# A change to a kernel

A Trainium2 kernel in raw Bass. Each change is traced through the code before it is run; then its result is given, and at the end why.

## The inputs

From the reference program:

~~~python
D_MODEL = 1024
BATCH = 1
SEQ = 256
DEPTH = 2
N_MIXERS = 3
NORM_EPS = 1e-6
ROPE_THETA = 500000.0
NEG_INF = -1e30
POS_OFFSET_MAX = 4096
DILATED_PAIRS = ((128, 1), (512, 4), (2048, 16))
A_GROUPS = len(DILATED_PAIRS)
A_HEAD_DIM = 128
A_HEADS = D_MODEL // A_HEAD_DIM
ROT_DIM = A_HEAD_DIM // 4
B_HEAD_DIM = 64
B_HEADS = D_MODEL // B_HEAD_DIM
B_DECAY_LORA = 64
B_ICLR_LORA = 64
B_GATE_LORA = 128
B_N_MU = 8
B_DECAY_SCALE = math.exp(-0.5)
B_GN_EPS = 64e-5
C_HEADS = D_MODEL // 64
C_Q_LORA = 384
C_KV_LORA = 128
C_NOPE = 64
C_ROPE = ROT_DIM
C_V = 64
Q_BLOCK = 128
D_FF = 2816
N_EXPERTS = 8
TOP_K = 2
D_FF_EXPERT = 3584
kernel_name = "hybrid_dilated_rwkv7_mla_moe_encoder"
~~~

The reference program's inputs, by name, type and shape:

~~~text
x: float32 [1, 256, 1024]
positions: int32 [1, 256]
ln_mix: float32 [2, 1024]
ln_ffn: float32 [2, 1024]
a_wqkv: float32 [1, 1024, 9216]
a_qk_norm: float32 [1, 2, 3, 128]
a_wo: float32 [1, 1024, 1024]
b_mu: float32 [1, 8, 1024]
b_wrkv: float32 [1, 3, 1024, 1024]
b_w0: float32 [1, 2, 1024]
b_w1: float32 [1, 2, 1024, 64]
b_w2: float32 [1, 2, 64, 1024]
b_a0: float32 [1, 2, 1024]
b_a1: float32 [1, 2, 1024, 64]
b_a2: float32 [1, 2, 64, 1024]
b_g1: float32 [1, 1024, 128]
b_g2: float32 [1, 128, 1024]
b_kk: float32 [1, 1024]
b_ka: float32 [1, 1024]
b_rk: float32 [1, 1024]
b_lnx: float32 [1, 2, 1024]
b_wo: float32 [1, 1024, 1024]
c_wa: float32 [0, 1024, 544]
c_qa_norm: float32 [0, 384]
c_kva_norm: float32 [0, 128]
c_wq_b: float32 [0, 384, 1536]
c_wkv_b: float32 [0, 128, 2048]
c_qk_norm: float32 [0, 2, 96]
c_wo: float32 [0, 1024, 1024]
f_w13: float32 [1, 1024, 5632]
f_w2: float32 [1, 2816, 1024]
m_router: float32 [1, 1024, 8]
m_w13: float32 [1, 8, 1024, 7168]
m_w2: float32 [1, 8, 3584, 1024]
~~~

## The kernel

This version passes the check below. Parts that the changes do not touch are left out, as marked.

~~~python
import collections
import math
from contextlib import ExitStack
import numpy as np
import concourse.bass as bass
from concourse import mybir
F32 = mybir.dt.float32
I32 = mybir.dt.int32
ALU = mybir.AluOpType
ACT = mybir.ActivationFunctionType
AX = mybir.AxisListType.X
P = 128
D = 1024
S = 256
T = S // P
# ... lines 16 to 24 left out
EXPERTS = 8
RH = 64
# ... lines 27 to 29 left out
COLS = (slice(0, RH), slice(RH, P))
# ... lines 31 to 54 left out
CAP = 96
OVER = 6
LIGHT = 64
RANK_AT = (0, 4, 1, 5, 2, 6, 3, 7)
IS_LIGHT = tuple(r >= 4 for r in RANK_AT)
ROOM = tuple(LIGHT if a else CAP for a in IS_LIGHT)
RUNS_AT = tuple((2 if a else 3) * (GE // 2) for a in IS_LIGHT)
RUNS0 = tuple(sum(RUNS_AT[:n]) for n in range(EXPERTS + 1))
RESULTS0 = tuple(2 + sum(1 if a and e < EXPERTS - 1 else 2 for e, a in enumerate(IS_LIGHT[:n])) for n in range(EXPERTS + 1))
# ... lines 64 to 69 left out
C_HALF = C_TIE + 64
C_ROW = C_HALF + 2
# ... lines 72 to 75 left out
C_ALL = C_FORCE + EXPERTS
U16, UOFF, L16, LOFF, UI, US, LI, LS = range(8)
def constants():
# ... lines 79 to 81 left out
    where = np.arange(S)
# ... lines 83 to 100 left out
    first, last = (i < P // 2)[:, None].astype(np.float32), (i >= P // 2)[:, None].astype(np.float32)
# ... lines 102 to 122 left out
def build(nc, x_in, xp_in, pos_in, const_in, mask_in, vec_in, rows_in, qk_rows, qk_cols, wqkv, awo, wrkv, w0, w1, w2, a0, a1, a2,
          g1, g2, bwo, fw13, fw2, router, mw13, mw2, out):
    ctx = ExitStack()
    with ctx:
        arena = ctx.enter_context(nc.sbuf_tensor("arena", [P, WORDS], F32))
        ps = ctx.enter_context(nc.psum_tensor("ps", [P, 8, 512], F32))
# ... lines 129 to 146 left out
        const = fixed.take(C_ALL)
# ... lines 148 to 193 left out
        place = m.take(T, EXPERTS + 1)
        place2 = m.take(T, 2 * EXPERTS)
# ... lines 196 to 207 left out
        pick = m.take(2, T, P)
        pickT = m.take(2, T, P)
# ... lines 210 to 213 left out
        yb = m.take(D)
# ... lines 215 to 247 left out
        def hid_block(j, t, i):
            n, h = 4 * j, down_blocks(j)
            rows, n = (hidF[0], n) if n < 16 else (hidF[1], n - 16)
# ... lines 251 to 351 left out
        pick_ok, pickT_ps, pickT_sb, picked_ps, picked_sb = (sem(n) for n in ("pick_ok", "pickT_ps", "pickT_sb", "picked_ps", "picked_sb"))
        up_ps, sge_sb, hide_sb, hidT_sb, down_ps, y_sb, back_ps, back_sb, last_half = (
            sem(n) for n in ("up_ps", "sge_sb", "hide_sb", "hidT_sb", "down_ps", "result_sb", "back_ps", "back_sb", "last_half"))
# ... lines 355 to 450 left out
        filled = [sum(32 if v < MOE0 else 16 for v in range(u + 1) if slot_in_turn[v] == r) for u, r in enumerate(slot_in_turn)]
        before_it = [max((v for v in range(u) if slot_in_turn[v] == r), default=None) for u, r in enumerate(slot_in_turn)]
# ... lines 453 to 462 left out
        def down_quarter(j, i, n):
            h = down_blocks(j)
            return unit(DN0 + j)[:, 0:2 * h * D].rearrange("p (k n) -> p k n", n=D)[:, h * i:h * i + h, 512 * n:512 * n + 512]
        for n, plan in enumerate(plans):
            for kind, g, u in plan:
                if kind == "down":
                    free[u] = (down_ps, n * (GE // 2) + g + 1)
                elif IS_LIGHT[n]:
                    free[u] = (up_ps, RUNS0[n] + g + 1)
                else:
# ... lines 473 to 478 stand in the diff
            return stat[:, 2 + t:3 + t]
        def qk_tile(n, t):
            return n // 9 * 12 + n % 9 // 3 * 4 + n % 3 * 2 + t
        def tile_half(n, t, half):
            if n % 3 < 2:
                return qn[:, n % 3, t].rearrange("p h d -> p (h d)")[:, 256 * half:256 * half + 256]
            return v[:, t, n % 9 // 3, 256 * half:256 * half + 256]
        def piece_home(eng, k):
            t, cols = k // 2, slice(k % 2 * 512, k % 2 * 512 + 512)
            eng.wait_ge(back_sb, RETURNED - 4 + k + 1)
            eng.dma_start(out[t * P:(t + 1) * P, cols], x[:, t, cols]).then_inc(out_done, 16)
        @block.sync
        def _(sp):
# ... lines 492 to 498 left out
            def ff_unit(kind, u, w13, wd, ff, rows=512):
# ... lines 500 to 502 left out
                else:
                    n = rows // P
                    s = unit(u)[:, 0:n * D].rearrange("p (k n) -> p k n", n=D)
                    halves(u, (s[:, 0:n // 2], s[:, n // 2:n]), (wd[:, 0:n // 2], wd[:, n // 2:n]))
            def wait_free(u):
                if u < U_QKV:
                    back = u - RQ_SLOTS
                elif u < U_QKV + R:
# ... lines 511 to 519 left out
            for u in range(U_QKV):
# ... lines 521 to 523 left out
                if u == 6:
                    sp.dma_start(const[:, C_TRI:C_ALL], const_in[:, C_TRI:C_ALL]).then_inc(in_mask, 16)
                    sp.dma_start(amask.rearrange("p t n -> p (t n)"), mask_in).then_inc(in_mask, 16)
                hg, g, kind = u // 9, u % 9 // 3, u % 3
                col = (kind * GROUPS + g) * D + hg * 512
# ... lines 529 to 547 left out
            def lora_params(q):
                c = q * RQ
                for j, (wj, w_bias) in enumerate(((w2[0], w0[0]), (w2[1], w0[1]), (a2[0], a0[0]), (a2[1], a0[1]))):
                    sp.dma_start(par_l[0:LORA, j], wj[:, c:c + RQ]).then_inc(in_par, 16)
                    sp.dma_start(par_l[LORA:LORA + 1, j], w_bias[c:c + RQ].unsqueeze(0)).then_inc(in_par, 16)
            sp.wait_ge(x_done, 4)
            for j, w in enumerate((w1[0], w1[1], a1[0], a1[1])):
# ... lines 555 to 560 left out
            def expert_unit(u, e):
                kind, g, _ = plans[(u - MOE0) // U_EXPERT][(u - MOE0) % U_EXPERT]
                tiled_unit(u, (mw13 if kind == "up" else mw2)[bass.ds(e, 1), g])
# ... lines 564 to 577 left out
            def diagonal_blocks(q):
# ... lines 579 to 581 left out
                for b in range(8):
                    c = slice(b * BLK, (b + 1) * BLK)
# ... lines 584 to 587 left out
                for half, dst in ((slice(0, RH), lin), (slice(RH, P), lin_x)):
# ... lines 589 to 598 left out
                for b in range(8):
                    c = slice(b * BLK, (b + 1) * BLK)
# ... lines 601 to 628 left out
            def first_free(u):
                slot = slot_of(u)
# ... lines 631 to 655 left out
            with sp.Fori(0, OVER) as j:
                with sp.If(j < many):
# ... lines 658 to 669 left out
                    for t in range(T):
                        sp.wait_ge(back_sb, j * 4 + (RETURNED + 2 * t + 2))
# ... lines 672 to 674 left out
        def _(pe):
            mm = pe.matmul
            def run(o, pairs, **kw):
                for n, (a, b) in enumerate(pairs):
                    last = mm(o, a, b, start=(n == 0), stop=(n == len(pairs) - 1))
                return last
# ... lines 681 to 813 left out
            for hg in range(HG):
# ... lines 815 to 916 left out
                def scores(j):
# ... lines 918 to 924 left out
                    run(ps[:, bank, S + P:512], [(qT[:, 2, h, q], kT[:, 2, h, q])]).then_inc(sc_ps, 1)
# ... lines 926 to 980 left out
            run(ps[:, 2, 0:S], [(lg1[:, k, :], MIXES[5][2][:, k, :]) for k in range(KB)]).then_inc(mix_ps, 1)
            def project(c):
# ... lines 983 to 987 left out
                run(ps[:, 6 + c % 2, :], [(MIXES[5 + j][2][:, k, t * P:(t + 1) * P], w[:, k, :]) for k in range(KB)]).then_inc(rkv_ps, 1)
# ... lines 989 to 1085 left out
            def chain_of(q, late):
                turn = [17 * late]
                def four(done, of, by, width=P, rows=slice(0, P), cols=slice(0, P)):
                    bank = 5 + turn[0] % 3
                    turn[0] += 1
                    if width == RH:
                        cols = slice(0, RH)
# ... lines 1093 to 1101 left out
            def head_turn(q):
# ... lines 1103 to 1219 left out
                for t in range(T):
                    last = run(ps[:, bank, t * RQ:(t + 1) * RQ], [(sgT[:, t * P:(t + 1) * P], par_g[q % 2])])
# ... lines 1222 to 1278 left out
            def out_part(n, ks):
                for t in range(T):
                    for k in ks:
                        mm(ps[:, 4 + 2 * n + t, :], moT[:, k, t * P:(t + 1) * P], w[n][:, k, :], start=(k == 0), stop=False)
# ... lines 1283 to 1295 left out
            def router_logits(t):
                for k in range(KB):
# ... lines 1298 to 1301 left out
                    last = mm(ps[:, 4 + 2 * t, 0:EXPERTS], hT[:, k, t * P:(t + 1) * P], rw[:, k, :], start=(k == 0), stop=(k == KB - 1))
                last.then_inc(lg_ps, 1)
            for t in range(T):
                for n in range(2):
                    if (t, n) == (1, 1):
                        x_transposes(0, (x_done, 6))
                    for k in (6, 7):
                        last = mm(ps[:, 4 + 2 * n + t, :], moT[:, k, t * P:(t + 1) * P], w[n][:, k, :], start=False, stop=(k == KB - 1))
# ... lines 1310 to 1315 left out
            run(ps[:, 5, 0:EXPERTS], [(tri(US), chosen[:, 0, :])])
            run(ps[:, 5, EXPERTS:2 * EXPERTS], [(tri(US), chosen[:, 1, :]), (ones, chosen[:, 0, :])]).then_inc(place_ps, 1)
            run(ps[:, 6, 0:EXPERTS], [(ones, chosen[:, 0, :]), (ones, chosen[:, 1, :])]).then_inc(place_ps, 1)
            def pick_transposes(c, b, chosen):
                pe.wait_ge(pick_ok, chosen * 2)
                for t in range(T):
                    last = pe.transpose(ps[:, 4, t * P:(t + 1) * P], pick[:, b, t, :], ident)
                last.then_inc(pickT_ps, 1)
            def gather_half(b, half, width, back=None):
                if half and back is not None:
                    pe.wait_ge(pickT_sb, back)
                for k in range(4):
                    f = (4 * half + k) * P
                    last = run(ps[:, (7, 4)[half], k * P:k * P + width], [(xn[:, t, f:f + P], pick[:, b, t, 0:width]) for t in range(T)])
                last.then_inc(picked_ps, 1)
            def scatter(results, b, back, width):
                pe.wait_ge(y_sb, results)
                pe.wait_ge(pickT_sb, back)
                for k in range(4):
                    t, h = k // 2, k % 2
                    run(ps[:, (4, 7, 0, 1)[k], :], [(pickT[0:width, b, t, :], yb[0:width, h * 512:(h + 1) * 512])]).then_inc(back_ps, 1)
            def expert(n, runs, results, light, c, b, plan, landed, between=None):
                per = 2 if light else 3
                def down_halves(g, w, first, end, rest=None):
                    for k in range(4):
                        if k == 2 and rest is not None:
                            rest()
                        for a, r in enumerate(COLS):
                            last = mm(ps[r, 5, :], hidT[:, g % 2, k, 0:64], w[:, k, a * 512:(a + 1) * 512],
                                      start=(first and k == 0), stop=(end and k == 3), skip_group_check=True)
                    return last
                def down_quarters(g, w, first, end):
                    for k in range(4):
                        for a, r in enumerate(QUADS):
                            last = mm(ps[r, 6, 0:256], hidT[:, g % 2, k, 64:CAP], w[:, k, a * 256:(a + 1) * 256],
# ... lines 1351 to 1353 left out
                for kind, g, u in plan:
                    by_half = n is EXPERTS - 1 and u == MOE_END - 1
                    if by_half:
                        pe.wait_ge(last_half, 16)
                    else:
                        landed(u)
                    if kind == "up":
                        w = unit(u).rearrange("p (k n) -> p k n", n=512)
# ... lines 1362 to 1367 stand in the diff
                            for a, r in enumerate(COLS):
                                last = mm(ps[r, g % 4, 0:256], picked[:, b, k, 0:64], w[:, k, a * 256:(a + 1) * 256], start=(k == 0), stop=(k == KB - 1))
                        last.then_inc(up_ps, 1)
                        pair.append(w)
                        if g % 2 and not light:
                            if p >= 2:
                                pe.wait_ge(hide_sb, runs + (3 * (p - 2) + 3))
                            if between is not None:
                                bank_back(n, p)
                            for k in range(KB):
                                for a, r in enumerate(QUADS):
                                    last = mm(ps[r, (7, 4)[p % 2], 0:256], picked[:, b, k, 64:CAP], pair[a % 2][:, k, a // 2 * 256:a // 2 * 256 + 256],
                                              start=(k == 0), stop=(k == KB - 1))
                            last.then_inc(up_ps, 1)
                        if g % 2:
                            pair = []
                            if between is not None:
                                between(p)
                    else:
                        w = unit(u).rearrange("p (k n) -> p k n", n=D)
                        first, end = g == 0, g == GE // 2 - 1
                        pe.wait_ge(hidT_sb, n * (GE // 2) + (g + 1))
                        if first:
                            pe.wait_ge(y_sb, results)
                        if light:
                            down_halves(g, w, first, end, (lambda: landed(u)) if by_half else None).then_inc(down_ps, 1)
                        elif end:
                            down_halves(g, w, first, end)
                            down_quarters(g, w, first, end).then_inc(down_ps, 1)
                        else:
                            down_quarters(g, w, first, end)
                            down_halves(g, w, first, end).then_inc(down_ps, 1)
            pe.wait_ge(rms_xn, 6)
# ... lines 1401 to 1408 stand in the diff
                elif p and n:
                    pe.wait_ge(back_sb, 4 * (n - 1) + (1, 2, 3, None, None, 4)[p - 1])
# ... lines 1411 to 1417 stand in the diff
                        pe.wait_ge(pickT_sb, n)
                    elif k == 2:
                        pe.wait_ge(back_sb, 4 * e + 1)
                    elif k == 3 and n + 1 < EXPERTS:
                        pe.wait_ge(picked_sb, 2 * (n + 1) + 1)
                    elif k == 3:
                        pe.wait_ge(back_sb, 4 * e + 2)
                    t, h = k // 2, k % 2
                    run(ps[:, (4, 7)[p % 2], :], [(pickT[0:ROOM[e], e % 2, t, :], yb[0:ROOM[e], h * 512:(h + 1) * 512])]).then_inc(back_ps, 1)
                elif p in (3, 4) and n + 1 < EXPERTS:
                    if p == 3:
                        pe.wait_ge(pick_ok, 2 * (n + 2))
                    if n:
                        pe.wait_ge(back_sb, 4 * (n - 1) + (p - 1))
                    gather_half((n + 1) % 2, p - 3, ROOM[n + 1])
                elif p == 6:
                    if n + 1 < EXPERTS:
                        pe.wait_ge(picked_sb, 2 * (n + 1) + 2)
                    else:
                        pe.wait_ge(back_sb, RETURNED - 5)
                    pick_transposes(n + 1, n % 2, n + 1)
            for n in range(EXPERTS):
                expert(n, RUNS0[n], RESULTS0[n], IS_LIGHT[n], n + 1, n % 2, plans[n], lambda u: arrived(pe, u), lambda p: side_work(n, p))
            pe.wait_ge(back_sb, RETURNED - 4)
# ... lines 1442 to 1450 stand in the diff
                with pe.If(j < many):
                    def landed(u):
                        pe.wait_ge(slot_full[slot_of(u)], j * (16 * over_uses[slot_of(u)]) + filled[u])
                    n = j + EXPERTS
                    pe.wait_ge(back_sb, j * 4 + RETURNED)
# ... lines 1456 to 1458 left out
                    expert(n, j * UPS + RUNS0[FULL], j * 2 + RESULTS0[FULL], False, n + 1, 0, over_plan, landed)
                    scatter(j * 2 + (RESULTS0[FULL] + 2), 0, j + (EXPERTS + 1), CAP)
        @block.scalar
        def _(act):
            act.dma_start(const[:, 0:C_TRI], const_in[:, 0:C_TRI]).then_inc(in_const, 16)
# ... lines 1464 to 1481 left out
            def heads_in(b):
                act.wait_ge(oT_ps, b + 1)
                for f in range(2):
                    last = act.activation(oT[:, 2 * b + f, :].rearrange("p (l q r) -> p r q l", q=4, r=4),
                                          ps[:, TURN_BANK[b], f * S:(f + 1) * S].rearrange("p (r q l) -> p r q l", r=4, q=4), ACT.Copy)
# ... lines 1487 to 1491 left out
            for hg in range(HG):
                def move(n, t):
                    kind, g = n % 3, n % 9 // 3
                    if kind < 2 and n >= hg * 9:
                        c = qk_tile(n, t)
                        act.wait_ge(qkT_ps, c + 1)
                        act.activation((qT, kT)[kind][:, g, :, t * P:(t + 1) * P],
                                       ps[:, 2 + c % 2, :].rearrange("p (h n) -> p h n", h=4), ACT.Copy,
# ... lines 1500 to 1511 left out
                def copy_first(n):
# ... lines 1513 to 1515 left out
                    act.activation(first_sum, ps[:, n % 2, 0:256], ACT.Copy, scale=x_scale(0)).then_inc(copied, 1)
                def copy_mid(n):
                    act.wait_ge(proj_ready, product(n, "S2"))
                    act.activation(mid_sum, ps[:, n % 2, 0:256], ACT.Copy, scale=x_scale(1)).then_inc(copied, 1)
                def copy_late(n):
                    act.wait_ge(proj_ready, product(n, "S1"))
                    act.activation(late_sum, ps[:, n % 2, 0:256], ACT.Copy, scale=x_scale(1)).then_inc(copied, 1)
                def copy_out(n):
                    act.wait_ge(proj_ready, product(n, "S4"))
                    act.activation(tile_half(n, 0, 1), ps[:, n % 2, 0:256], ACT.Copy, scale=x_scale(0)).then_inc(copied, 1)
# ... lines 1526 to 1529 left out
                for n in range(hg * 10, hg * 9 + 9):
                    if n == 0:
                        for t in range(T):
                            act.wait_ge(proj_ready, t + 1)
                            act.wait_ge(rms_rt, t + 1)
                            act.activation(qn[:, 0, t].rearrange("p h d -> p (h d)"), ps[:, 2 * t, :], ACT.Copy, scale=x_scale(t)).then_inc(copied, 1)
# ... lines 1536 to 1564 left out
                for j in range(8):
# ... lines 1566 to 1569 left out
                    act.activation(pT[:, c % 2].rearrange("p a b -> p (a b)"), ps[:, 2, :], ACT.Copy).then_inc(pT_sb, 1)
                    if hg == 0:
                        if j == 1:
                            copy_mid(9)
                        elif j == 3:
                            copy_late(9)
                        elif j == 4:
                            copy_first(10)
                        elif j == 5:
# ... lines 1579 to 1582 left out
            def ff_copied(dst, bank, count):
                act.wait_ge(proj_ready, count)
                act.activation(dst, ps[:, bank, 0:256], ACT.Copy).then_inc(copied, 1)
# ... lines 1586 to 1589 left out
            def ff_turned_in(i):
                act.wait_ge(turned_ps, i + 1)
                act.activation(hid_rows(i).rearrange("p f s -> p (f s)"), ps[:, 2 + i % 2, :], ACT.Copy).then_inc(turned_in, 1)
# ... lines 1593 to 1612 left out
            act.activation(down_first, ps[:, DOWN_BANK["P1"], :], ACT.Copy).then_inc(copied, 1)
# ... lines 1614 to 1622 left out
            act.activation(xn2[:, 1, 512:D], x[:, 1, 512:D], ACT.Square, accum_out=stat[:, 56:57]).then_inc(half_ss, 1)
# ... lines 1624 to 1627 left out
            def project_out(c):
                act.wait_ge(rkv_ps, c + 1)
                bank = 4 + c if c < 4 else 6 + c % 2
                act.activation(rkv[:, c // 4, c % 2, (c // 2 % 2) * 512:(c // 2 % 2 + 1) * 512], ps[:, bank, :], ACT.Copy).then_inc(rkv_sb, 1)
            for c in range(4):
                project_out(c)
            for j in range(5):
                act.wait_ge(mix_ps, j + 1)
                rows = COLS[j % 2] if j < 4 else slice(0, P)
                dst = loraT[(0, 2, 1, 3)[j]][0:LORA, :] if j < 4 else sgT
                f = (ACT.Tanh, ACT.Copy, ACT.Tanh, ACT.Copy, ACT.Sigmoid)[j]
                act.activation(dst, ps[rows, j // 2, 0:S], f).then_inc(mix_sb, 1)
# ... lines 1640 to 1658 left out
            def operands_out(q, i):
                b = 2 * (i % 2)
                act.wait_ge(tA.ps, at_set(q, i))
                act.activation(ar_of(q, i).rearrange("p a b c -> p (a b c)"), ps[:, b, :], ACT.Copy).then_inc(tA.sb, 1)
                act.wait_ge(tB.ps, at_set(q, i))
                act.activation(bk[i].rearrange("p a b c -> p (a b c)"), ps[:, b + 1, :], ACT.Copy).then_inc(tB.sb, 1)
            def system_out(q, i):
# ... lines 1666 to 1669 left out
                act.activation(Xs[:, m0:m0 + 4, :].rearrange("p (a f) n -> p a f n", f=2),
                               ps[:, b:b + 2, 0:S].rearrange("p f (a n) -> p a f n", a=2), ACT.Copy).then_inc(X.sb, 1)
            def values_out(q, i):
# ... lines 1673 to 1675 left out
                act.activation(z0l[d] if i % 2 else z0e[d], src, ACT.Copy).then_inc(z0.sb, 1)
            def head_turn(q):
                nq = q + 1 if q + 1 < NQ else None
                at = [0]
                def out_of(s, late, d, dst, width=P, cols=None):
                    bank = 5 + at[0] % 3
                    at[0] += 1
                    if s:
                        cols = cols or slice(0, width)
                        act.wait_ge(s.ps, chain(q, late, d))
                        act.activation(dst[:, :, cols], ps[:, bank, 0:4 * width].rearrange("p (a b) -> p a b", b=width)[:, :, cols], ACT.Copy).then_inc(s.sb, 1)
# ... lines 1687 to 1689 left out
                for d in range(2):
                    out_of(ET, 0, d, ETm[d], cols=block_span(q, 0, 1 - d, BLK))
                    out_of(E, 0, d, Em[d], cols=block_span(q, 0, d, BLK))
# ... lines 1693 to 1696 left out
                for d in range(2):
                    out_of(E2T, 0, d, E2Tm[d], cols=block_span(q, 0, 1 - d, 2 * BLK))
# ... lines 1699 to 1715 left out
                out_of(ET, 1, 0, ETm[0], cols=block_span(q, 1, 1, BLK))
                out_of(E, 1, 0, Em[0], cols=block_span(q, 1, 0, BLK))
                at[0] = 21
                out_of(ET, 1, 1, ETm[1], cols=block_span(q, 1, 0, BLK))
                out_of(E, 1, 1, Em[1], cols=block_span(q, 1, 1, BLK))
                for d in range(2):
                    out_of(z1, 1, d, zl[d][0], RH)
                for d in range(2):
                    out_of(E2T, 1, d, E2Tm[d], cols=block_span(q, 1, 1 - d, 2 * BLK))
                act.wait_ge(gate_ps, q + 1)
                act.wait_ge(head_done, q + 1)
                act.activation(gate.rearrange("p t n -> p (t n)"), ps[:, 5 + 29 % 3, :], ACT.Copy).then_inc(gate_sb, 1)
# ... lines 1728 to 1731 left out
                act.activation(y_sum.rearrange("p t n -> p (t n)"), ps[:, 4, :], ACT.Copy).then_inc(Y.sb, 1)
# ... lines 1733 to 1759 left out
            for b in range(4):
# ... lines 1761 to 1764 left out
                act.activation(moT[:, 2 * b:2 * b + 2, :].rearrange("p a s -> p (a s)"), ps[:, b, :], ACT.Copy).then_inc(oT_sb, 1)
            def x_turned_out(t):
                for b in (2, 3):
                    act.wait_ge(x_turned, 4 * t + b + 1)
                    act.activation(hT[:, 2 * b:2 * b + 2, t * P:(t + 1) * P],
                                   ps[:, b, :].rearrange("p (f s) -> p f s", f=2)[:, :, t * P:(t + 1) * P], ACT.Copy).then_inc(x_turned_sb, 1)
            rms_squares(3, d_b.rearrange("p k s -> p (k s)")[:, 0:D], (x_done, 6, 8), x_turned_out)
            for t in range(T):
                act.wait_ge(rms_rt, 6 + t + 1)
                act.activation(xn[:, t, :], x[:, t, :], ACT.Copy, scale=stat[:, 14 + t:15 + t]).then_inc(rms_xn, 1)
            act.wait_ge(lg_soft, 1)
            act.activation(logits.rearrange("p a b -> p (a b)"), logits.rearrange("p a b -> p (a b)"), ACT.Exp).then_inc(lg_soft, 1)
            def pickT_out(c, b):
                act.wait_ge(pickT_ps, c)
                act.activation(pickT[:, b].rearrange("p t n -> p (t n)"), ps[:, 4, 0:S], ACT.Copy).then_inc(pickT_sb, 1)
            def expert(n, runs, light, before_last=None):
                per = 2 if light else 3
# ... lines 1782 to 1784 left out
                    act.wait_ge(up_ps, runs + (j + 1))
                    if j >= 2:
                        act.wait_ge(hide_sb, runs + (j - 1))
                    act.activation(sg_e[RH:P, j % 2, :], ps[0:RH, bank, 0:256], ACT.Silu).then_inc(sge_sb, 1)
                if before_last:
# ... lines 1790 to 1797 stand in the diff
            for k in (0, 2):
                piece_home(act, k)
            act.wait_ge(order_ok, 2)
            many = act.value_load(over_i[0:1, 0:1], min_val=0, max_val=OVER)
            with act.Fori(0, OVER) as j:
                with act.If(j < many):
# ... lines 1804 to 1806 left out
        def _(dve):
# ... lines 1808 to 1817 left out
            def rms_scale(n, t, xn):
                dve.wait_ge(rms_ss, n * T + t + 1)
                c = 4 * n + t
                dve.tensor_scalar(stat[:, c:c + 1], stat[:, c:c + 1], 1.0 / D, EPS, ALU.mult, ALU.add).then_inc(rms_ms, 1)
                dve.wait_ge(rms_rt, n * T + t + 1)
                dve.tensor_scalar(xn[:, t, :], x[:, t, :], stat[:, c + 2:c + 3], None, ALU.mult).then_inc(rms_xn, 1)
            def rms_gain(n, t, gain, dst, banks):
                for b in range(4):
                    dve.wait_ge(rms_tp, 8 * n + 4 * t + b + 1)
                    for f in range(2):
                        k = 2 * b + f
                        dve.tensor_scalar(dst[:, k, t * P:(t + 1) * P], ps[:, banks[b], f * S + t * P:f * S + (t + 1) * P],
                                          vec[:, gain * KB + k:gain * KB + k + 1], None, ALU.mult).then_inc(rms_h, 1)
            def add_and_norm(n, add, xn, gain, dst, banks):
# ... lines 1832 to 1835 left out
                rms_gain(n, 0, gain, dst, banks)
                add(1, 1)
                rms_scale(n, 1, xn)
                rms_gain(n, 1, gain, dst, banks)
# ... lines 1840 to 1842 left out
            for t in range(T):
                dve.wait_ge(rms_ss, t + 1)
                dve.tensor_scalar(stat[:, t:t + 1], stat[:, t:t + 1], 1.0 / D, EPS, ALU.mult, ALU.add).then_inc(rms_ms, 1)
# ... lines 1846 to 1851 left out
            link(dve.tensor_tensor(ang[:, 1], const[:, C_FREQ:C_FREQ + 16].unsqueeze(1).broadcast_to([P, T, 16]),
                                   posf.unsqueeze(2).broadcast_to([P, T, 16]), ALU.mult))
# ... lines 1854 to 1891 left out
            def scaled_tile(n, t):
                if n % 3 < 2:
# ... lines 1894 to 1896 left out
                    dve.tensor_tensor(qn[:, n % 3, t], qn[:, n % 3, t],
                                      stat[:, b + 4:b + 8].unsqueeze(2).broadcast_to([P, 4, HEAD]), ALU.mult).then_inc(proj_taken, 1)
# ... lines 1899 to 1972 left out
            def add_to_x(n0, banks):
                def add(t, h):
                    dve.wait_ge(wo_ps, n0 + 2 * t + h + 1)
                    dve.tensor_tensor(x[:, t, h * 512:(h + 1) * 512], x[:, t, h * 512:(h + 1) * 512], ps[:, banks[2 * h + t], :], ALU.add).then_inc(x_done, 1)
# ... lines 1977 to 2102 left out
            dve.tensor_scalar(stat[:, 9:10], stat[:, 9:10], 1.0 / D, stat[:, 57:58], ALU.mult, ALU.add).then_inc(rms_ms, 1)
# ... lines 2104 to 2184 left out
            def inverse_rows(q, lo, hi):
# ... lines 2186 to 2190 left out
                inv, rows = corners(inv_room), corners(lin_room)
                for i in range(lo, hi):
                    p = prod[:, 0:2 * i * i].rearrange("p (b k j) -> p b k j", b=2, j=i)
                    link(dve.tensor_tensor(p, inv[:, :, 0:i, 0:i].rearrange("p b j k -> p b k j"),
                                           rows[:, :, i, 0:i].unsqueeze(2).broadcast_to([P, 2, i, i]), ALU.mult))
                    link(dve.tensor_reduce(inv[:, :, i, 0:i], p, AX, ALU.add))
            def times(dst, a, b):
                p = prod.rearrange("p (i k j) -> p i k j", i=HB, k=HB)
                link(dve.tensor_tensor(p, b.rearrange("p j k -> p k j").unsqueeze(1).broadcast_to([P, HB, HB, HB]),
                                       a.unsqueeze(2).broadcast_to([P, HB, HB, HB]), ALU.mult))
# ... lines 2201 to 2210 left out
            def head_turn(q):
# ... lines 2212 to 2217 left out
                def step_u(n, late, d, a):
                    r = (slice(RH, P), slice(0, RH))[d]
# ... lines 2220 to 2222 left out
                def chain_step(s, n, late):
                    for d in range(2):
                        z = zl[d] if late else ze[d]
                        if s is z2:
                            dve.wait_ge(z1.sb, chain(q, late, d))
                            step(s, n + d, late, d, z[1], z[0])
                        elif s is z3:
# ... lines 2230 to 2250 left out
                for d in range(2):
                    for f in range(2):
                        r = slice(f * RH, f * RH + RH)
                        dve.tensor_tensor(S0[d][r, f::2, :], ps[r, 5 + 16 % 3, 2 * d * RH:2 * (d + 1) * RH].rearrange("p (a n) -> p a n", a=2),
                                          pm[q % 2][d][r].unsqueeze(2).broadcast_to([RH, 2, RH]), ALU.mult).then_inc(St.sb, 1)
# ... lines 2256 to 2310 left out
            def spread(n):
                return per_head(n).unsqueeze(3).broadcast_to([P, T, 4, RH])
# ... lines 2313 to 2321 left out
            dve.tensor_scalar(small[:, 24:32], small[:, 24:32], 1.0 / RH, GN_EPS, ALU.mult, ALU.add).then_inc(gn_last, 1)
            dve.wait_ge(gn_last, 2)
            link(dve.tensor_tensor(heads(y), heads(y), spread(32), ALU.mult))
            link(dve.tensor_tensor(y, y, last_row[0], ALU.mult))
            link(dve.tensor_tensor(y, y, last_row[1], ALU.add))
# ... lines 2327 to 2337 stand in the diff
            dve.memset(yb[:, 0:512], 0.0).then_inc(y_sb, 1)
            dve.memset(yb[:, 512:D], 0.0).then_inc(y_sb, 1)
            dve.wait_ge(in_router, 16)
            dve.tensor_tensor(rw, rw, vec[:, 3 * KB:4 * KB].unsqueeze(2).broadcast_to([P, KB, EXPERTS]), ALU.mult).then_inc(router_ok, 1)
            add = add_to_x(4, (4, 5, 6, 7))
# ... lines 2343 to 2347 left out
            def mean_square(t):
                dve.wait_ge(rms_ss, 6 + t + 1)
                dve.tensor_scalar(stat[:, 12 + t:13 + t], stat[:, 12 + t:13 + t], 1.0 / D, EPS, ALU.mult, ALU.add).then_inc(rms_ms, 1)
# ... lines 2351 to 2364 left out
            other = logits.unsqueeze(2).broadcast_to([P, T, EXPERTS, EXPERTS])
            own = logits.unsqueeze(3).broadcast_to([P, T, EXPERTS, EXPERTS])
            tie = const[:, C_TIE:C_TIE + 64].rearrange("p (a b) -> p a b", a=8)
            link(dve.tensor_tensor(cmp_a, other, own, ALU.is_gt))
            link(dve.tensor_tensor(cmp_b, other, own, ALU.is_equal))
            link(dve.tensor_tensor(cmp_b, cmp_b, tie.unsqueeze(1).broadcast_to([P, T, EXPERTS, EXPERTS]), ALU.mult))
# ... lines 2371 to 2374 left out
            p8 = place[:, :, 0:EXPERTS]
# ... lines 2376 to 2378 left out
            choose(0, lambda t: place[:, t, 0:1])
            top = stat[:, 40:42]
            link(dve.tensor_reduce(top, logits, AX, ALU.max))
            dve.tensor_tensor(logits, logits, top.unsqueeze(2).broadcast_to([P, T, EXPERTS]), ALU.subtract).then_inc(lg_soft, 1)
# ... lines 2383 to 2386 left out
            link(dve.tensor_tensor(logits, logits, top.unsqueeze(2).broadcast_to([P, T, EXPERTS]), ALU.mult))
            def in_turn(dst, src):
                n = src.shape[1]
                link(dve.tensor_tensor(cmp_a[:, 0:n], turn_of.unsqueeze(1).broadcast_to([P, n, EXPERTS, EXPERTS]),
                                       src.unsqueeze(2).broadcast_to([P, n, EXPERTS, EXPERTS]), ALU.mult))
                link(dve.tensor_reduce(dst, cmp_a[:, 0:n], AX, ALU.add))
            def turns():
# ... lines 2394 to 2396 left out
                link(dve.tensor_tensor(keyed, counts, const[:, C_FORCE:C_FORCE + E], ALU.max))
                other, own = keyed.unsqueeze(1).broadcast_to([P, E, E]), keyed.unsqueeze(2).broadcast_to([P, E, E])
                link(dve.tensor_tensor(cmp_a[:, 0], other, own, ALU.is_gt))
                link(dve.tensor_tensor(cmp_b[:, 0], other, own, ALU.is_equal))
# ... lines 2401 to 2403 left out
                link(dve.tensor_tensor(turn_of, rank.unsqueeze(1).broadcast_to([P, E, E]),
                                       const[:, C_RANK:C_RANK + E].unsqueeze(2).broadcast_to([P, E, E]), ALU.is_equal))
                in_turn(expert_at[:, 0:1], const[:, C_ROW:C_ROW + E].unsqueeze(1))
                dve.tensor_copy(expert_no, expert_at[:, 0]).then_inc(order_ok, 1)
                in_turn(place2[:, :, 0:E], p8)
                link(dve.tensor_copy(p8, place2[:, :, 0:E]))
                in_turn(comb[:, :, 1:E + 1], logits)
                link(dve.tensor_copy(comb[:, :, E + 1:2 * E + 1], comb[:, :, 1:E + 1]))
            def overflow_list():
                E, n = EXPERTS, OVER
                link(dve.tensor_copy(expert_at[:, 1], expert_at[:, 0]))
                in_turn(keyed.unsqueeze(1), counts.unsqueeze(1))
                for h in range(2):
                    over = full_e[:, 0, h * E:(h + 1) * E]
                    room = const[:, C_ROOM + h * E:C_ROOM + (h + 1) * E]
                    link(dve.tensor_tensor(place2[:, :, h * E:(h + 1) * E], p8, room.unsqueeze(1).broadcast_to([P, T, E]), ALU.subtract))
                    link(dve.tensor_tensor(over, keyed, room, ALU.is_gt))
                    link(dve.tensor_tensor(cmp_b[:, h], tie, over.unsqueeze(1).broadcast_to([P, E, E]), ALU.mult))
# ... lines 2422 to 2425 left out
                for j in range(n):
                    link(dve.scalar_tensor_tensor(full_e[:, 2], full_e[:, 1], float(j), full_e[:, 0], ALU.is_equal, ALU.mult))
                    link(dve.tensor_tensor(full_e[:, 3], full_e[:, 2], const[:, C_ROW:C_ROW + 2 * E], ALU.mult))
# ... lines 2429 to 2432 left out
            def gain_of(half, width):
                return vec[:, 3 * KB + 4 * half:3 * KB + 4 * half + 4].unsqueeze(2).broadcast_to([P, 4, width])
            def picked_half(c, b, half, width):
                dve.wait_ge(picked_ps, c * 2 + (half - 1))
                dve.tensor_tensor(picked[:, b, 4 * half:4 * half + 4, 0:width], ps[:, (7, 4)[half], :].rearrange("p (k n) -> p k n", k=4)[:, :, 0:width],
                                  gain_of(half, width), ALU.mult).then_inc(picked_sb, 1)
            def picked_out(c, b, width):
                for half in range(2):
                    picked_half(c, b, half, width)
# ... lines 2442 to 2448 stand in the diff
            def add_back(c, weight):
                for n in range(4):
                    t, h = n // 2, n % 2
                    cols = slice(h * 512, (h + 1) * 512)
                    dve.wait_ge(back_ps, c * 4 + (n - 3))
                    dve.scalar_tensor_tensor(x[:, t, cols], ps[:, (4, 7, 0, 1)[n], :], weight(t), x[:, t, cols], ALU.mult, ALU.add).then_inc(back_sb, 1)
# ... lines 2455 to 2471 left out
            def expert(n, runs, light, side=None):
                per = 2 if light else 3
                for p in range(GE // 2):
                    for i in range(per):
# ... lines 2476 to 2479 left out
                        if i == 1:
# ... lines 2481 to 2484 left out
                            if light:
                                last.then_inc(hidT_sb, 1)
                        elif i == 2:
                            dve.wait_ge(hide_sb, runs + (j + 1))
                            last_turned(p).then_inc(hidT_sb, 1)
                    if side is not None:
                        side(n, p)
                if light:
                    return
                dve.wait_ge(down_ps, n * (GE // 2) + GE // 2)
                dve.wait_ge(back_ps, n * 4)
                for a, r in enumerate(QUADS):
# ... lines 2497 to 2509 stand in the diff
                    overflow_list()
            picked_out(1, 0, CAP)
            turns()
            for n in range(EXPERTS):
# ... lines 2514 to 2520 stand in the diff
            many = dve.value_load(over_i[0:1, 0:1], min_val=0, max_val=OVER)
# ... lines 2522 to 2528 stand in the diff
                    dve.wait_ge(out_done, j * 32 + 96)
                    dve.memset(over_f, 0.0)
        @block.gpsimd
        def _(pool):
            n_step = 0
# ... lines 2534 to 2547 left out
            for hg in range(HG):
                for j in range(18):
# ... lines 2550 to 2555 left out
                    def along(r):
                        return r.unsqueeze(1).broadcast_to([P, 4, r.shape[-1]])
# ... lines 2558 to 2586 left out
            def spread(n):
                return per_head(n).unsqueeze(3).broadcast_to([P, T, 4, RH])
            def row_of(a, n):
                return a[:, n, :].unsqueeze(1).broadcast_to([P, T, RQ])
            def rkv_of(n, q):
                return rkv[:, n, :, q * RQ:(q + 1) * RQ]
            def add_up(n, src):
# ... lines 2594 to 2597 left out
                link(pool.tensor_tensor(per_head(n).unsqueeze(3), v[:, :, :, 0:1], v[:, :, :, 1:2], ALU.add))
# ... lines 2599 to 2627 left out
            def group_norm(q):
                y, row, qs = y_sum, rowsB[q % 2], slice(q * RQ, (q + 1) * RQ)
# ... lines 2630 to 2658 left out
def kernel(**inputs):
# ... lines 2660 to 2665 left out
    given = {
        "x": a["x"][0],
        "xp": a["x"][0].reshape(16, 4, 4, D).transpose(2, 1, 0, 3).reshape(S, D),
# ... lines 2669 to 2689 left out
~~~

## The check

Each version is built for the chip and then run in the instruction-level simulator with its race detector on. The run must end, and the outputs must be finite and agree with the reference within bounds. A version can fail by a data race, a semaphore race, a deadlock, NaN or inf, wrong values, a read of memory that it has not written, or a refusal by the build. The simulator fills memory that was never written with NaN and refuses most reads of bytes that still belong to an earlier tile. The race detector takes semaphore waits and drains, with what follows from them, as order. Queue order serves between TensorE's matmuls and transposes, except in the row-tile case below; on another engine it does not order a compute instruction's write after an earlier compute instruction's read, whatever the distance. It also counts as data races, when nothing orders them, two engines on one PSUM bank and 32-partition quadrant, reads included; two matmuls from different row tiles of one tiling mode into one bank and quadrant; and two Pool instructions in which different Q7 cores both read or both write the same 16 partitions, the cores being counted from each operand's start partition. A wait on an engine's compute instruction covers its earlier compute instructions. Most reads of SBUF or PSUM bytes last written under another tensor's name are refused, padding included.

## Change 1, to the kernel above

~~~diff
--- before.py
+++ after.py
@@ -473,6 +473,7 @@
                     free[u] = (up_ps, RUNS0[n] + 3 * (g // 2) + 3)
         RETURNED = 4 * EXPERTS
         LAST_BANK = (4, 7, 0, 1)
+        ROW_BANKS = (4, 3, 7, 1)
         over_plan = expert_plan(MOE_END)
         over_uses = [slot_in_turn[MOE_END:].count(r) for r in range(R)]
         def x_scale(t):
@@ -1362,6 +1363,8 @@
                         p = g // 2
                         if p >= 2:
                             pe.wait_ge(hide_sb, runs + (per * (p - 2) + g % 2 + 1))
+                        if g % 2 and between is not None:
+                            odd_bank_back(n, p)
                         for k in range(KB):
                             if g == 0 and k % 4 == 0:
                                 pe.wait_ge(picked_sb, c * 2 + (k // 4 - 1))
@@ -1401,8 +1404,17 @@
             pe.wait_ge(pick_ok, 2)
             gather_half(0, 0, CAP)
             gather_half(0, 1, CAP)
+            def rows_back(e, t, banks):
+                for a, r in enumerate(COLS):
+                    last = mm(ps[:, banks[2 * t + a], :], pickT[r, e % 2, t, :], yb[r, 0:512], start=True, stop=True)
+                last.then_inc(back_ps, 2)
+            def odd_bank_back(n, p):
+                if p in (1, 2) and n and IS_LIGHT[n - 1]:
+                    pe.wait_ge(back_sb, 4 * (n - 1) + 2 * p)
             def bank_back(n, p):
-                if p == 0 and n:
+                if p in (1, 2) and n and IS_LIGHT[n - 1]:
+                    pe.wait_ge(back_sb, 4 * (n - 1) + 2 * p)
+                elif p == 0 and n:
                     pe.wait_ge(back_sb, 4 * (n - 1))
                 elif p in (4, 5) and n + 1 < EXPERTS:
                     pe.wait_ge(picked_sb, 2 * (n + 1) + (p - 3))
@@ -1411,7 +1423,12 @@
             def side_work(n, p):
                 if p and not IS_LIGHT[n]:
                     pe.wait_ge(hide_sb, RUNS0[n] + 3 * (p - 1) + 3)
-                if p in (0, 1, 2, 5) and n:
+                if n and IS_LIGHT[n - 1] and p < T:
+                    if p == 0:
+                        pe.wait_ge(y_sb, RESULTS0[n])
+                        pe.wait_ge(pickT_sb, n)
+                    rows_back(n - 1, p, ROW_BANKS)
+                elif p in (0, 1, 2, 5) and n and not IS_LIGHT[n - 1]:
                     k, e = (0, 1, 2, None, None, 3)[p], n - 1
                     if k == 0:
                         pe.wait_ge(y_sb, RESULTS0[n])
@@ -1442,9 +1459,8 @@
             pe.wait_ge(pickT_sb, EXPERTS)
             pe.wait_ge(hide_sb, RUNS0[FULL])
             pe.wait_ge(y_sb, RESULTS0[FULL])
-            for k in range(4):
-                t, h = k // 2, k % 2
-                run(ps[:, LAST_BANK[k], :], [(pickT[0:ROOM[-1], (EXPERTS - 1) % 2, t, :], yb[0:ROOM[-1], h * 512:(h + 1) * 512])]).then_inc(back_ps, 1)
+            for t in range(T):
+                rows_back(EXPERTS - 1, t, LAST_BANK)
             pe.wait_ge(order_ok, 2)
             many = pe.value_load(over_i[0:1, 0:1], min_val=0, max_val=OVER)
             with pe.Fori(0, OVER) as j:
@@ -1790,8 +1806,12 @@
                     before_last()
                 act.wait_ge(down_ps, n * (GE // 2) + GE // 2)
                 act.wait_ge(back_ps, n * 4)
-                for a, r in enumerate(COLS[:1] if n is EXPERTS - 1 else COLS):
-                    last = act.activation(yb[0:RH, a * 512:(a + 1) * 512], ps[r, 5, :], ACT.Copy)
+                if light:
+                    rows = COLS[0] if n is EXPERTS - 1 else slice(0, P)
+                    last = act.activation(yb[rows, 0:512], ps[rows, 5, :], ACT.Copy)
+                else:
+                    for a, r in enumerate(COLS):
+                        last = act.activation(yb[0:RH, a * 512:(a + 1) * 512], ps[r, 5, :], ACT.Copy)
                 last.then_inc(y_sb, 1)
             for n in range(EXPERTS):
                 expert(n, RUNS0[n], IS_LIGHT[n], lambda: pickT_out(n + 1, n % 2))
@@ -2327,11 +2347,14 @@
             link(dve.tensor_tensor(y, y, b_[q % 2], ALU.add))
             dve.wait_ge(gate_sb, NQ)
             dve.tensor_tensor(mixo[:, :, q * RQ:(q + 1) * RQ], y, gate, ALU.mult).then_inc(head_done, 1)
-            def choose(b, where, used=None):
+            def choose(b, where, light=False, used=None):
                 if used is not None:
                     dve.wait_ge(picked_ps, used)
+                slot = const[:, C_ROW:C_ROW + P].unsqueeze(1)
+                if light:
+                    slot = const[:, C_ROW:C_ROW + LIGHT].unsqueeze(1).broadcast_to([P, 2, LIGHT])
                 for t in range(T):
-                    dve.tensor_scalar(pick[:, b, t, :], const[:, C_ROW:C_ROW + P], where(t), None, ALU.is_equal).then_inc(pick_ok, 1)
+                    dve.tensor_scalar(pick[:, b, t, :].rearrange("p (a n) -> p a n", a=slot.shape[1]), slot, where(t), None, ALU.is_equal).then_inc(pick_ok, 1)
             link(dve.memset(ones, 1.0))
             dve.memset(comb, 0.0)
             dve.memset(place, 4.0 * S)
@@ -2442,7 +2465,7 @@
             def piece_back(e, k, bank=(4, 7, 4, 7)):
                 t, h = k // 2, k % 2
                 cols = slice(h * 512, (h + 1) * 512)
-                dve.wait_ge(back_ps, 4 * e + k + 1)
+                dve.wait_ge(back_ps, 4 * e + (2 * t + 2 if IS_LIGHT[e] else k + 1))
                 if e:
                     dve.wait_ge(back_sb, 4 * (e - 1) + k + 1)
                 dve.scalar_tensor_tensor(x[:, t, cols], ps[:, bank[k], :], comb[:, t, e + 1:e + 2], x[:, t, cols], ALU.mult, ALU.add).then_inc(back_sb, 1)
@@ -2497,13 +2520,17 @@
                     last = dve.tensor_copy(yb[RH:CAP, a * 256:(a + 1) * 256], ps[r, 6, 0:256])
                 last.then_inc(y_sb, 1)
             def side_work(n, p):
-                if p in (0, 1, 2, 5) and n:
+                if n and IS_LIGHT[n - 1]:
+                    if p < T:
+                        piece_back(n - 1, 2 * p + 1, ROW_BANKS)
+                        piece_back(n - 1, 2 * p, ROW_BANKS)
+                elif p in (0, 1, 2, 5) and n:
                     piece_back(n - 1, (0, 1, 2, None, None, 3)[p])
                 if n + 1 < EXPERTS:
                     if p == 1:
                         if n:
                             dve.wait_ge(pickT_ps, n)
-                        choose((n + 1) % 2, lambda t: place[:, t, n + 1:n + 2])
+                        choose((n + 1) % 2, lambda t: place[:, t, n + 1:n + 2], IS_LIGHT[n + 1])
                     elif p in (3, 4):
                         picked_half(n + 2, (n + 1) % 2, p - 3, ROOM[n + 1])
                 if n == 1 and p == 5:
@@ -2514,7 +2541,7 @@
                 expert(n, RUNS0[n], IS_LIGHT[n], side_work)
             dve.wait_ge(down_ps, EXPERTS * (GE // 2))
             dve.wait_ge(back_ps, RETURNED - 4)
-            dve.tensor_copy(yb[0:RH, 512:D], ps[COLS[1], 5, :]).then_inc(y_sb, 1)
+            dve.tensor_copy(yb[RH:P, 0:512], ps[COLS[1], 5, :]).then_inc(y_sb, 1)
             for k in range(4):
                 piece_back(EXPERTS - 1, k, LAST_BANK)
             dve.wait_ge(order_ok, 2)
@@ -2522,7 +2549,7 @@
             with dve.Fori(0, OVER) as j:
                 with dve.If(j < many):
                     e = dve.value_load(over_i[0:1, bass.ds(j + 1, 1)], min_val=0, max_val=2 * EXPERTS - 1)
-                    choose(0, lambda t: place2[:, t, bass.ds(e, 1)], j * 2 + 2 * EXPERTS)
+                    choose(0, lambda t: place2[:, t, bass.ds(e, 1)], used=j * 2 + 2 * EXPERTS)
                     picked_out(j + (EXPERTS + 1), 0, CAP)
                     expert(j + EXPERTS, j * UPS + RUNS0[FULL], False)
                     add_back(j + (EXPERTS + 1), lambda t: comb[:, t, bass.ds(e + 1, 1)])
~~~

### Trace

1. Hunks in order.
- H1: constant `ROW_BANKS = (4, 3, 7, 1)`.
- H2: PE `expert`, a call `odd_bank_back(n, p)` before odd-g up matmuls (banks `g % 4`, so 1 or 3).
- H3: new `rows_back` (two matmuls from `pickT[r]` and `yb[r, 0:512]`, `back_ps` += 2), `odd_bank_back`, and a first branch in `bank_back` (`back_sb`).
- H4: PE `side_work`, after a light expert `rows_back` at p = 0, 1 into `ROW_BANKS`.
- H5: final scatter through `rows_back` with `LAST_BANK`.
- H6: ACT copies bank 5 of a light expert to `yb[rows, 0:512]`.
- H7: `choose` gains `light`, which writes a doubled one-hot into `pick`.
- H8: `piece_back` waits `back_ps` at `2t + 2` for light e.
- H9: DVE `side_work`, pieces 2p+1 then 2p at p < T, and `choose` gets `IS_LIGHT[n + 1]`.
- H10: last DVE copy goes to `yb[RH:P, 0:512]`.
- H11: overflow `choose` passes `used=` by name.

2. Constants. `RANK_AT = (0,4,1,5,2,6,3,7)` makes 1, 3, 5, 7 light. The new paths run at n = 2, 4, 6 (all heavy, e = 1, 3, 5) and at the tail for e = 7. RETURNED = 32. GE is left out; `side_work` names p up to 6.

3. Values. `down_halves` puts column half a on partitions `COLS[a]` of bank 5. The straight copy leaves half a in `yb[COLS[a], 0:512]`. The light `choose` writes columns 0:64 and 64:128 of `pick` alike, so `pickT` rows 0:64 and 64:128 hold the same one-hot. `rows_back` writes bank `banks[2t + a]` with token tile t, half a, and `piece_back` k = 2t + h reads `bank[k]`. The indices agree. `gather_half` with width 64 reads the first copy only. A token placed at 64 or above matches neither copy, and before the change it fell outside `0:ROOM[e]`. Results are unchanged.

4. Legality. Both operands of each new matmul start at the same partition (0 or 64), K = 64, and the output is 128 × 512 fp32, one bank. The broadcast `slot` is [P, 2, 64] and matches the rearranged output; in the heavy case both are [P, 1, 128]. The H10 copy now runs from partitions 64:128 to 64:128 with a single input, from PSUM. `yb` was memset over all 128 partitions, so each read byte has a writer under that name.

5. Counts. Every expert still adds 4 to `back_ps` and 4 to `back_sb`, and `y_sb` keeps one increment per copy group. For e = 1, `back_ps` goes 4, 6, 8, and DVE waits for 6, 6, 8, 8, all values that are reached. ACT's `back_ps >= 4n` still guards the rewrite of `yb`. DVE now issues k = 1, 0, 3, 2, so `back_sb` 5 means bank 3 read, 6 bank 4, 7 bank 1, 8 bank 7.

6. PE order for n = 2. g0 writes bank 0, g1 bank 1, quads(0) bank 7. side(0) writes banks 4 and 3, then g2 writes bank 2. g3 writes bank 3 after `back_sb >= 4 + 2 = 6`, which covers both DVE reads, and quads(1) into bank 4 has the same wait. side(1) writes banks 7 and 1. g5 (bank 1) and quads(2) (bank 7) wait for 8. These overwrites are closed by `odd_bank_back` and `bank_back`.

7. Are earlier readers finished before `rows_back` writes?
- Bank 7 at side(1): `hide_sb >= RUNS0[2] + 3` covers the reads of quads(0).
- Bank 1 at side(1): g1 is run 2 of that pair, covered by the same wait, taking `hide_sb` as the bank release that the `p >= 2` waits use.
- Bank 4 at side(0): `pickT_sb >= n` covers ACT's read of the transposes. `bank_back(2, 0)` waits `back_sb >= 4`, covering expert 0's pieces.
- Bank 3 at side(0): its last user is an odd-g up run of light expert 1. PE waited on `hidT_sb` for each of expert 1's down groups and waits `y_sb >= RESULTS0[2]`, which follows the last `down_ps`. The DVE lines 2476 to 2484 that tie `hidT_sb` to the bank read are left out. The printed chain places that increment after the hidden values of the pair exist.

8. Matmuls from different row tiles into one bank? The Trainium skill, "PSUM — Partial Sum Buffer", states that different row tiles must not access one bank at the same time and need synchronisation. Within one `rows_back` the tiles go to different banks: 4 and 3, then 7 and 1. The tail uses 4, 7, 0, 1, all distinct. The 64-row tile at partition 64 writes banks 3 and 1 for e = 1, 3, 5, and banks 7 and 1 at the tail. The tile at partition 0 writes banks 4 and 7, and banks 4 and 0 at the tail. Only bank 7 changes tile: tile 0 at n = 6, p = 1, tile 64 at the tail. Between them PE waits `back_sb >= 28`, and that DVE increment follows `back_ps >= 24`. Neighbouring up matmuls, quads, gathers and transposes contract over 128 rows, another tiling mode. The heavy scatters use `0:96` from row 0, and reach banks 4 and 7 only.

9. Later waits with the new order, n = 2. The gather at p = 3 waits `back_sb >= 6` and writes bank 7, and p = 4 waits 7 and writes bank 4. PE has already waited for 8 at p = 2, so both are covered. The branch `(1, 2, 3, None, None, 4)[p - 1]` at p = 3 gives 7, and at p = 6 gives 8, both reachable. For n = 6, n + 1 = 7 < 8, so p = 4 and 5 take the `picked_sb` branch and no `None` is reached.

10. Deadlock? DVE side(2, 0) follows its p = 0 runs and needs `back_ps` 6, which PE gives after `y_sb` and `pickT_sb`, both from ACT's expert 1. PE's g3 needs `back_sb` 6 from that DVE side, which needs nothing later from PE. At p = 1, PE side(1) needs `hide_sb` of pair 0 and DVE needs `back_ps` 8; g5 then gets 8. No cycle forms.

11. Read-modify-write of `x` on DVE. `piece_back(e, k)` waits `back_sb >= 4(e-1) + k + 1`, assuming order k = 0..3. For e = 2, k = 0 it waits for 5, but piece (1, 0) is increment 6. For k = 2 it waits for 7 against 8. The direct line falls short, so a transitive order is needed. Piece (2, 0) also waits `back_ps >= 9`, from PE at n = 3, and PE waited `back_sb >= 8` at n = 2, p = 2 before that matmul. That orders all four of expert 1's pieces first. For light e the predecessor is heavy and in plain order. The tail keeps k = 0..3, so `piece_home` counts hold.

12. Tail. ACT reads bank 5 partitions 0:64 and DVE 64:128, different quadrants, and they write disjoint `yb` rows. PE waits `y_sb >= RESULTS0[FULL]`; FULL is left out, and RESULTS0 counts 2 for e = 7. The DVE write to `yb[64:128]` follows `back_ps >= 28`, past expert 6's reads of rows 0:96. ACT's light write to rows 64:96 follows `back_ps >= 4n`, which follows DVE's heavy copy through `y_sb`. In reverse, DVE's heavy copy waits `back_ps >= 4n` after `rows_back`.

13. `pick` rewrite. `choose` still waits `pickT_ps >= n`, and the byte range written is unchanged.

14. Weighing. No fault follows from the printed lines. The riskiest new access is the row-tile write into bank 3 at p = 0, closed by `pe.wait_ge(y_sb, RESULTS0[n])` and reused only after `odd_bank_back`. The next is the reordered update of `x`, closed through PE's wait for `back_sb >= 4n`. The forecast is a pass.

Verdict before the run: it passes the check (chance of passing: 77 in 100).

### Result

The version passed the check. It also gave the right result on a Trainium2 chip.

## Why change 1 passed

A near version failed with a data race:

~~~text
PsumBankConflict: PSUM bank conflict (core 0): DVE READ(ps) and the earlier Activation READ(ps) both use PSUM bank 5, partitions 0-31, and nothing orders them: the earlier instruction is Activation instruction #683 and engine DVE is only synchronized with Activation instructions through #681.
Prior Instruction I-12315 : ACT Activation wait:S[back_ps]>=28 out=[dt.float32@arena_set+42458:[[57040, 128], [1, 256]]] in=[dt.float32@ps_set+2560:[[4096, 128], [1, 256]], 0, 1, 0] func=ActivationFunctionType.Copy  update:S[result_sb]++1
[cut]
~~~

From that version to this one:

~~~diff
--- before.py
+++ after.py
@@ -1808,6 +1808,6 @@
                 act.wait_ge(back_ps, n * 4)
                 if light:
-                    cols = slice(0, 256 if n is EXPERTS - 1 else 512)
-                    last = act.activation(yb[:, cols], ps[:, 5, cols], ACT.Copy)
+                    rows = COLS[0] if n is EXPERTS - 1 else slice(0, P)
+                    last = act.activation(yb[rows, 0:512], ps[rows, 5, :], ACT.Copy)
                 else:
                     for a, r in enumerate(COLS):
@@ -2542,5 +2542,5 @@
             dve.wait_ge(down_ps, EXPERTS * (GE // 2))
             dve.wait_ge(back_ps, RETURNED - 4)
-            dve.tensor_copy(yb[:, 256:512], ps[:, 5, 256:512]).then_inc(y_sb, 1)
+            dve.tensor_copy(yb[RH:P, 0:512], ps[COLS[1], 5, :]).then_inc(y_sb, 1)
             for k in range(4):
                 piece_back(EXPERTS - 1, k, LAST_BANK)
~~~

The easiest place to break is the tail, where ScalarE and VectorE both evacuate bank 5 for the last expert. Both wait only on `down_ps` and `back_ps >= 28`, and no printed line makes one wait for the other. The deciding rule comes from the check and from the Trainium skill, "PSUM — Partial Sum Buffer": two engines on one bank and 32-partition quadrant collide, reads included and even at disjoint columns, while different quadrants of one bank are safe.

This version splits by partition. `rows = COLS[0] if n is EXPERTS - 1 else slice(0, P)` keeps ScalarE on partitions 0:64, and `dve.tensor_copy(yb[RH:P, 0:512], ps[COLS[1], 5, :])` keeps VectorE on 64:128. The kernel before the change was protected by the same split, `COLS[:1]` against `COLS[1]`.

The near version split by column over all 128 partitions: `ps[:, 5, cols]` with 256 columns, and `ps[:, 5, 256:512]`. The message shows I-12315 waiting `back_ps>=28`, reading 128 partitions by 256 columns and raising `result_sb`, against a DVE read of bank 5, partitions 0-31. The DVE instruction is cut from the message and is likely that `tensor_copy`. It is synchronized only through Activation #681, short of #683. Message and skill page agree.

The trace in hindsight. Step 12 decided it: the two tail reads of bank 5 lie in different quadrants. No ordering claim is found false, but step 8's "banks 4 and 7 only" holds just for the scatters inside the expert loop: the overflow `scatter` with `CAP` rows also writes banks 0 and 1, after `pe.wait_ge(back_sb, j * 4 + RETURNED)`. Recounted: `back_ps` 6, 6, 8, 8 for e = 1, `back_sb` 5 to 8 for banks 3, 4, 1, 7, and 28 = RETURNED − 4.

Step 7 rested on left-out DVE lines for the release of bank 3 and took `hide_sb` as the bank release. Step 12 rested on the unprinted FULL, and step 2 on the unprinted GE. The clean race-detector run settles those orderings, step 8's row tiles and step 11's transitive order on `x`. The chip run separately shows a right result.

To carry over. When a change alters how two engines share the evacuation of one PSUM bank with no wait between them, check that they split by 32-partition quadrant. A split by columns still collides, reads against reads included.
